# A change to a kernel

A Trainium2 kernel in raw Bass. Each change is traced through the code before it is run; then its result is given, and at the end why.

## The inputs

From the reference program:

~~~python
D_MODEL = 1024
BATCH = 1
SEQ = 1024
DEPTH = 2
DEC_BATCH = 1
DEC_SEQ = 32
PAST_LEN = 512
CHUNK = 64
CONV_W = 4
A_HEADS = 8
A_DK = 128
A_DV = 128
A_QK = A_HEADS * A_DK
A_VW = A_HEADS * A_DV
A_CONV_CH = 2 * A_QK + A_VW
B_HEADS = 16
B_HD = 64
B_W = B_HEADS * B_HD
BAND_CHUNKS = 8
BAND_ROWS = BAND_CHUNKS * CHUNK
MAX_REL = 128
C_HEADS = 8
C_DK = 128
C_DV = 256
C_QK = C_HEADS * C_DK
C_VW = C_HEADS * C_DV
GATE_RANK = 16
GATE_TAU = 16.0
GLA_BLOCK = 16
MEM_LEN = 256
M_HEADS = 4
M_HD = 128
M_W = M_HEADS * M_HD
EPS = 1e-6
L0_SPLITS = (A_CONV_CH, A_HEADS, A_HEADS, A_VW, B_W, B_W, B_W, B_W)
L1_SPLITS = (C_QK, C_QK, C_VW, GATE_RANK, C_VW)
L0_IN = sum(L0_SPLITS)
L1_IN = sum(L1_SPLITS)
kernel_name = 'hybrid_streaming_encoder_step'
~~~

The reference program's inputs, by name, type and shape:

~~~text
x_prompt: float32 [1, 1024, 1024]
x_sample: float32 [1, 32, 1024]
mem_prompt: float32 [1, 256, 1024]
state_l0_gdn_conv: float32 [1, 3, 3072]
state_l0_gdn: float32 [1, 8, 128, 128]
cache_l0_band_k: float32 [1, 512, 16, 64]
cache_l0_band_v: float32 [1, 512, 16, 64]
cache_l0_mem_k: float32 [1, 256, 4, 128]
cache_l0_mem_v: float32 [1, 256, 4, 128]
state_l1_gla: float32 [1, 8, 128, 256]
cache_l1_mem_k: float32 [1, 256, 4, 128]
cache_l1_mem_v: float32 [1, 256, 4, 128]
l0_norm_g: float32 [1024]
l0_w_in: float32 [1024, 8208]
l0_conv_w: float32 [4, 3072]
l0_a_log: float32 [8]
l0_dt_bias: float32 [8]
l0_a_onorm_g: float32 [128]
l0_b_q_g: float32 [64]
l0_b_k_g: float32 [64]
l0_b_rel_bias: float32 [16, 257]
l0_w_out: float32 [2048, 1024]
l0_mnorm_g: float32 [1024]
l0_mem_norm_g: float32 [1024]
l0_w_mkv: float32 [1024, 1024]
l0_mk_g: float32 [128]
l0_w_mq: float32 [1024, 1024]
l0_mq_g: float32 [128]
l0_w_mo: float32 [512, 1024]
l1_norm_g: float32 [1024]
l1_w_in: float32 [1024, 6160]
l1_w_gate_up: float32 [16, 1024]
l1_gate_bias: float32 [1024]
l1_c_onorm_g: float32 [256]
l1_w_out: float32 [2048, 1024]
l1_mnorm_g: float32 [1024]
l1_mem_norm_g: float32 [1024]
l1_w_mkv: float32 [1024, 1024]
l1_mk_g: float32 [128]
l1_w_mq: float32 [1024, 1024]
l1_mq_g: float32 [128]
l1_w_mo: float32 [512, 1024]
~~~

## The kernel

This version passes the check below. Parts that the changes do not touch are left out, as marked.

~~~python
import math
from contextlib import ExitStack
import concourse.bass as bass
from concourse import mybir
F32 = mybir.dt.float32
ACT = mybir.ActivationFunctionType
ALU = mybir.AluOpType
AX = mybir.AxisListType
ds = bass.ds
D = 1024
KD = D // 128
NP, NS = 1024, 32
NTOK = NP + NS
TILES = 9
PAD = TILES * 128
CHUNK = 64
NCH = NP // CHUNK
# ... lines 18 to 23 left out
def wait(eng, sem, value):
    if not isinstance(value, int) or value > 0:
        eng.wait_ge(sem, value)
def semaphores(nc, ctx, prefix):
    made = []
    def sem(name):
        made.append(nc.alloc_semaphore(name=prefix + name))
        return made[-1]
# ... lines 32 to 36 left out
def rows(t):
    return NS if isinstance(t, int) and t == TILES - 1 else 128
# ... lines 39 to 41 left out
def over_tiles(eng, first, second, behind=True):
# ... lines 43 to 50 left out
    with eng.Fori(1, 3) as i:
        two(i)
    both((7, 1, 3, first), (6, 0, 3, second))
# ... lines 54 to 66 stand in the diff
        TP = ctx.enter_context(nc.psum_tensor("turn_TP", [128, 2, KD, 128], F32))
# ... lines 68 to 75 stand in the diff
            @block.sync
            def _(sp):
# ... lines 78 to 89 stand in the diff
                    pe.wait_ge(squared, t + 1)
                    wait(pe, rooted, t - 1)
                    for k in range(KD):
                        mm = pe.matmul(PS[:, t % 2, 0:rows(t)], ones[:, :], sq[:, t % 2, k, 0:rows(t)], start=k == 0, stop=k == KD - 1)
                    mm.then_inc(summed, 1)
                pe.wait_ge(ident_ok, 1)
                pe.wait_ge(consts, 1)
# ... lines 97 to 103 stand in the diff
                    if t:
                        total(t - 1)
# ... lines 106 to 111 stand in the diff
                    act.wait_ge(summed, t + 1)
                    wait(act, h_out, t - 1)
                    act.activation(rs[:, t % 2, 0:r], PS[:, t % 2, 0:r], ACT.Ln, scale=1.0 / D, bias=eps[:, 0:1]).then_inc(rooted, 1)
                    act.wait_ge(rooted, t + 1)
                    act.activation(rs[:, t % 2, 0:r], rs[:, t % 2, 0:r], ACT.Exp, scale=-0.5).then_inc(rs_ok, 1)
# ... lines 117 to 126 stand in the diff
            @block.gpsimd
            def _(pool):
                pool.memset(ident[:, :], 0.0).then_inc(cleared, 1)
# ... lines 130 to 135 stand in the diff
                dve.memset(eps[:, :], EPS).then_inc(consts, 1)
                dve.memset(hT[:, :, NTOK:PAD], 0.0)
                dve.wait_ge(g_ld, 16)
                for t in range(TILES):
                    r = rows(t)
                    dve.wait_ge(copied, t + 1)
                    dve.wait_ge(rs_ok, t + 1)
                    for k in range(KD):
                        mm = dve.scalar_tensor_tensor(hT[:, k, cols(t)], xT[:, k, cols(t)], g[:, k:k + 1], rs[:, t % 2, 0:r],
                                                      ALU.mult, ALU.mult)
                    mm.then_inc(h_out, 1)
H_A = 8
GC = 384
LEVELS = 6
GDN_ORDER = [3, 2, 1, 0]
GDN_COL = [0, 1024, 2048, 3088]
def gdn_weights(W, w_ld, w_in):
# ... lines 153 to 159 stand in the diff
        sem = semaphores(nc, ctx, "gdn_")
        taps = sb("taps", [128, 24, 7])
        tok = sb("tok", [128, H_A, 4, TILES])
# ... lines 163 to 168 left out
        mg = sb("mg", [128, 2, KD])
        mss = sb("mss", [128, 2, 2])
        U = sb("U", [128, 3, 3 + NP + 3 + CHUNK])
# ... lines 172 to 194 stand in the diff
        S = sb("S", [128, 2, 128])
        Ss = sb("Ss", [128, 128])
        Sn = sb("Sn", [128, 128])
        OF = sb("OF", [128, PAD])
# ... lines 199 to 204 left out
        tails = sb("tails", [128, 18])
# ... lines 206 to 208 left out
        X3 = ctx.enter_context(nc.psum_tensor("gdn_X3", [128, 3, 512], F32))
# ... lines 210 to 213 left out
        beta, G, eg, egl, fresh = halves[32:32 + H_A, 0:PAD], halves[0:H_A, PAD:2 * PAD], EG[0:H_A, :], OF[0:H_A, :], line(TT, 0)
        raw7 = conv[0:7, :, :].rearrange("p j n -> p (j n)")[:, 0:3 * 1024]
        ab = P3[:, :, :].rearrange("p c n -> p (c n)")
        pt, px, pb = X3[:, 0, :], X3[:, 1, :], X3[:, 2, :]
        M = [buf[:, 0:KD, :].rearrange("p k n -> p (k n)") for buf in (AT, QK)]
        mT = [[BT, VV], [KR, KE]]
        w_mkv = [w.rearrange("(k p) n -> p k n", p=128) for w, _, _, _ in mem_layers]
        W_mem = [W[:, 2 * x:2 * x + 2, :, :].rearrange("p j k n -> p (j k n)").rearrange("p (k n) -> p k n", k=4) for x in (1, 0)]
        mem_tiles = [[tap[:, 0:1024], U[:, 2, 0:1024]], [zraw[:, 0:1024], sall[:, :, :].rearrange("p h n -> p (h n)")[:, 0:1024]]]
        mem_tiles = [[x.rearrange("p (k n) -> p k n", k=4) for x in two] for two in mem_tiles]
        mem_out = [U[:, 0, 512 * m:512 * m + 512] for m in range(2)]
# ... lines 225 to 231 stand in the diff
        mk_done, mk_out, mk_st = sem("mk_done"), sem("mk_out"), [sem("mk_st0"), sem("mk_st1")]
        gb_ld = sem("gb_ld")
        proj_done, proj_out = sem("proj_done"), sem("proj_out")
        padded, params, conv_step, tails_ok = sem("padded"), sem("params"), sem("conv_step"), sem("tails_ok")
        v_taps, conv_v = sem("v_taps"), sem("conv_v")
        silu_z, silu, eg_ok = sem("silu_z"), sem("silu"), sem("eg_ok")
        k_turn, q_turn, v_turn, tail_out = sem("k_turn"), sem("q_turn"), sem("v_turn"), sem("tail_out")
# ... lines 239 to 250 left out
        ORDER, COL = GDN_ORDER, GDN_COL
# ... lines 252 to 282 left out
        with nc.Block() as block:
            @block.sync
            def _(sp):
                def load_w(n, j, col):
                    sp.dma_start(W[:, j, :, :], w_cols[:, :, ds(col, 128)]).then_inc(w_ld[j], 16)
                def load_gates(n):
                    sp.dma_start(GB[:, 0:CW], gate_rows[ds(n, 1), 0:CW].to_broadcast([128, CW])).then_inc(gb_ld, 16)
                def store_state(h):
                    sp.wait_ge(s_ok, h * N + N)
                    sp.dma_start(state_p[ds(h, 1), :, :].rearrange("o d v -> d (o v)"), S[:, 0, :]).then_inc(st_p, 16)
                    sp.dma_start(state_s[ds(h, 1), :, :].rearrange("o d v -> d (o v)"), Sn[:, :]).then_inc(st_s, 16)
                def store_tails(h):
                    sp.wait_ge(tail_out, h + 1)
                    for j in (1, 2, 0):
                        col = h * 128 + 1024 * j
                        sp.dma_start(conv_p[:, ds(col, 128)], tailsT[3 * j:3 * j + 3, :]).then_inc(st_tail, 16)
                        sp.dma_start(conv_s[:, ds(col, 128)], tailsT[9 + 3 * j:12 + 3 * j, :]).then_inc(st_tail, 16)
                def store_out(h):
# ... lines 301 to 313 stand in the diff
                    store_tails(h)
                sp.wait_ge(wab_ok, 1)
# ... lines 316 to 322 left out
                for m in range(2):
                    sp.dma_start(M[m], mem[128 * m:128 * m + 128, :]).then_inc(ld_mem, 16)
# ... lines 325 to 345 stand in the diff
                def load_mem_t(l, i):
                    sp.dma_start(mem_tiles[l][i], mem_T[l].rearrange("(k p) t -> p k t", p=128)[:, 4 * i:4 * i + 4, :]).then_inc(mt_ld[l][i], 16)
                sp.wait_ge(proj_done, (H_A - 1) * 12 + 6)
# ... lines 349 to 351 left out
                sp.wait_ge(proj_done, H_A * 12)
                load_mem_w(1)
                store_state(H_A - 2)
                sp.wait_ge(tails_ok, H_A * 2)
# ... lines 356 to 361 left out
                def mem_rows(x):
                    l, c = x // 4, x // 2 % 2
                    for m in range(2):
                        sp.wait_ge(mk_out, 2 * (x // 2) + m + 1)
                        sp.dma_start(mem_layers[l][2 + c][128 * m:128 * m + 128, :], mem_out[m]).then_inc(mk_st[m], 16)
# ... lines 367 to 385 left out
            def _(pe):
# ... lines 387 to 424 left out
                def head(h, more, before):
                    steps = project(h + 1) if more else mem_steps()
# ... lines 427 to 513 left out
                    for c in range(N):
                        t, a, P, _ = chunk(c)
                        state = S[:, c % 2, :] if c < NCH else Ss[:, :]
# ... lines 517 to 532 left out
                        pe.matmul(X3[:, 2, 0:128], KZ[:, a, t, :], Ub[:, t % 2, :], start=True, stop=True).then_inc(su_done, 1)
# ... lines 534 to 539 left out
                        fill(FILL["su"])
                        if c in TURN_AT:
                            turn_out(h, TURN_AT[c])
# ... lines 543 to 558 stand in the diff
                for c, (c0, w) in enumerate(BANKS):
                    for k in range(KD):
                        mm = pe.matmul(P3[0:40, c, 0:w], wab[:, k, :], hT[:, k, c0:c0 + w], start=k == 0, stop=k == KD - 1)
                mm.then_inc(ab_done, 1)
                pe.wait_ge(ld_raw, 32)
                for n in range(24):
                    mm = pe.transpose(pt[:, 7 * n:7 * n + 7], raw7[:, 128 * n:128 * n + 128], ident[0:7, 0:7])
                mm.then_inc(taps_done, 1)
# ... lines 567 to 574 stand in the diff
                for q, (row, p0) in enumerate(((G, 0), (beta, 32), (eg, 0), (egl, 0))):
                    for t in range(TILES):
                        c = (q * TILES + t) * H_A
# ... lines 578 to 584 stand in the diff
                head(H_A - 1, False, True)
                turn_out(H_A - 1, 2)
            @block.scalar
            def _(act):
                def proj_copy(n, m):
                    j, (c0, w) = ORDER[m // 3], JOBS[m % 3]
                    act.wait_ge(proj_done, n * 12 + m + 1)
# ... lines 592 to 594 left out
                    else:
# ... lines 596 to 599 left out
                        wait(act, tails_ok, n * 2)
                        dst = U[:, j, 3 + c0:3 + c0 + w]
                        if c0 + w > NP:
# ... lines 603 to 605 left out
                            act.activation(dst, pj[:, m % 2, w:w + NS], ACT.Copy).then_inc(proj_out, 1)
                            return
                    act.activation(dst, pj[:, m % 2, 0:w], ACT.Copy).then_inc(proj_out, 1)
                def mem_copy(i):
                    x, m = i // 2, i % 2
                    act.wait_ge(mk_done, 4 * x + 3 + m)
                    if x == 0:
                        act.wait_ge(conv_step, H_A * 8)
                        act.wait_ge(tails_ok, H_A * 2)
                    else:
                        act.wait_ge(mk_st[m], 16 * x)
                    act.activation(mem_out[m], pj[:, m, :], ACT.Copy).then_inc(mk_out, 1)
                def gates(n, g):
                    act.wait_ge(diffs, n * TILES + 3 * g + 3)
                    act.activation(g3(dec, g), g3(dec, g), ACT.Exp).then_inc(dec_ok, 1)
                def head(h, more, before):
# ... lines 622 to 685 left out
                    for c in range(N):
# ... lines 687 to 690 left out
                        if c % 2 == 0 and c:
                            u = t - 1
                            act.wait_ge(o_add, h * TILES + u + 1)
                            act.activation(VV[:, u, :], OI[:, u, :], ACT.Square, accum_out=oss[:, u:u + 1]).then_inc(o_sq, 1)
# ... lines 695 to 730 left out
                act.wait_ge(a_step, 7)
                act.wait_ge(cleared, 2)
# ... lines 733 to 738 stand in the diff
                act.wait_ge(m_sq, 2)
                act.activation(mss[:, 1, :], mss[:, 0, :], ACT.Ln, scale=1.0 / D, bias=eps[:, 0:1]).then_inc(m_root, 1)
# ... lines 741 to 744 left out
                for m in range(2):
                    act.activation(M[m], M[m], ACT.Copy, scale=mss[:, 1, m:m + 1]).then_inc(m_scaled, 1)
# ... lines 747 to 756 left out
                act.wait_ge(tok_done, 1)
# ... lines 758 to 763 left out
            def _(dve):
# ... lines 765 to 773 left out
                def finish(h, g):
# ... lines 775 to 779 left out
                    dve.scalar_tensor_tensor(OF[:, c0:c0 + w], P3[:, 2, 0:w], onorm[:, 0:1], zs[:, c0:c0 + w],
                                             ALU.mult, ALU.mult).then_inc(o_fin, 1)
                def head(h, more, before):
# ... lines 783 to 788 left out
                        P = slice(64 * a, 64 * a + 64)
                        dve.tensor_copy(cz[P, a, :], tok[P, ds(h, 1), 3, :].rearrange("p o t -> p (o t)")).then_inc(params, 1)
# ... lines 791 to 805 stand in the diff
                            dve.scalar_tensor_tensor(conv[:, j, :], U[:, j, k:k + n], cwc[:, j, k:k + 1], conv[:, j, :],
                                                     ALU.mult, ALU.add).then_inc(conv_step, 1)
                        if x == 0 and before:
# ... lines 809 to 830 left out
                    for g in range(3):
                        dve.wait_ge(qk_done, h * 3 + g + 1)
                        dve.tensor_tensor(g3(QK, g), p3(X3, g), g3(dec, g), ALU.mult).then_inc(qk_ok, 1)
                    for g in range(3):
                        dve.wait_ge(masked, h * 18 + g + 1)
                        dve.tensor_tensor(g3(TT, g), eye, g3(BT, g), ALU.subtract).then_inc(tt_ok, 1)
                    for g in range(3):
                        dve.wait_ge(tt_ok, h * 18 + g + 1)
                        dve.transpose(g3(TM, g), g3(TT, g)).then_inc(tm_ok, 1)
                    dve.wait_ge(rk_ok, h * 2 + 2)
                    for g in range(3):
                        dve.wait_ge(v_turn, h * 4 + (g + 1 if g < 2 else 4))
                        dve.tensor_tensor(g3(VB, g), p3(X3, g), by_token(rk, g), ALU.mult).then_inc(vb_ok, 1)
                    wait(dve, st_tail, h * 96)
                    dve.tensor_copy(tailsT[:, :], X3[0:18, 2, GC:GC + 128]).then_inc(tail_out, 1)
# ... lines 846 to 872 left out
                    for c in range(N):
# ... lines 874 to 892 left out
                        if ends_tile(c):
                            dve.wait_ge(o_done, h * TILES + t + 1)
                            dve.wait_ge(inter_ok, h * N + c + 1)
                            dve.tensor_tensor(OI[:, t, :], OI[:, t, :], P3[:, t % 2, 0:128], ALU.add).then_inc(o_add, 1)
# ... lines 897 to 902 left out
                    mean_square(2)
                    finish(h, 1)
# ... lines 905 to 911 stand in the diff
                    ins.then_inc(d_step, 1)
                    dve.wait_ge(d_step, n[0])
# ... lines 914 to 919 left out
                step(dve.tensor_tensor_scan(G[:, 0:CW], fresh[:, 0:CW], sp_[:, 0:CW], 0.0, ALU.mult, ALU.add))
                step(dve.memset(G[:, CW:PAD], 0.0))
# ... lines 922 to 934 stand in the diff
                places_of = tok[:, :, :, :].rearrange("p h q t -> p q t h")
                by_place = [bank[:, 0:4 * TILES * H_A].rearrange("p (q t h) -> p q t h", q=4, t=TILES) for bank in (px, pb)]
# ... lines 937 to 939 left out
                dve.wait_ge(p_step, 4 + LEVELS)
# ... lines 941 to 943 left out
                head(0, True, False)
# ... lines 945 to 949 left out
            def _(pool):
# ... lines 951 to 958 left out
                pool.memset(U[:, :, NP + 6 + NS:], 0.0).then_inc(padded, 1)
                pool.memset(causal[:, :], 0.0).then_inc(p_step, 1)
                pool.memset(level[:, :, :], 0.0).then_inc(p_step, 1)
                pool.wait_ge(p_step, 2)
                pool.affine_select(out=causal[:, :], in_=causal[:, :], compare_op=ALU.is_ge, fill=NEG, base=0,
                                   pattern=[[1, 128]], channel_multiplier=-1).then_inc(p_step, 1)
                for l in range(LEVELS):
                    v = level[:, l, :].rearrange("p (b u r) -> p b u r", u=2, r=1 << l)[:, :, 1, :]
                    pool.memset(v, 1.0).then_inc(p_step, 1)
                pool.wait_ge(p_step, 3 + LEVELS)
                pool.memset(causal[0:CHUNK, CHUNK:128], NEG).then_inc(p_step, 1)
# ... lines 970 to 1002 left out
                def head(h, more, before):
                    wait(pool, ws_done, h * N)
                    wait(pool, s_ok, h * N)
                    pool.tensor_copy(Ss[:, :], sall[:, ds(h, 1), :].rearrange("p o n -> p (o n)")).then_inc(ss_ok, 1)
                    if before:
                        scale_out(h - 1, 2)
                    pool.wait_ge(params, h * 5 + 4)
                    wait(pool, w_done, h * 3)
                    wait(pool, su_done, h * N)
                    for l in range(LEVELS):
                        if l == 0:
                            for g in range(3):
                                pool.wait_ge(k_rows, h * 3 + g + 1)
                                pool.tensor_tensor(g3(KE, g), g3(KR, g), by_token(cur[:, 1, :], g), ALU.mult).then_inc(ke_ok, 1)
                        elif l == 3:
                            pool.wait_ge(eg_ok, h + 1)
                            pool.wait_ge(silu, h * 6 + 4)
                            for g in range(3):
                                pool.tensor_tensor(WQ[:, 3 * g:3 * g + 3, 1:3, :].rearrange("p t s n -> p t (s n)"),
                                                   act3[:, 0, 384 * g:384 * g + 384].rearrange("p (t n) -> p t n", t=3),
                                                   EG[:, 384 * g:384 * g + 384].rearrange("p (t n) -> p t n", t=3),
                                                   ALU.mult).then_inc(qg_ok, 1)
                        elif l >= 4:
                            a = l - 4
                            for g in range(3):
                                pool.tensor_tensor(g3(KZ[:, a, :, :], g), g3(KR, g), by_token(cz[:, a, :], g), ALU.mult).then_inc(kz_ok, 1)
                        mask = level[:, l, :].unsqueeze(1).broadcast_to([128, 3, 128])
                        for g in range(3):
                            pool.wait_ge(at_ok, h * 3 + g + 1)
                            if l == 1:
                                pool.wait_ge(tt_ok, h * 18 + g + 1)
                            elif l > 1:
                                pool.wait_ge(v_done, h * 15 + 3 * (l - 2) + g + 1)
                            pool.tensor_tensor(g3(BT, g), g3(AT, g), mask, ALU.mult).then_inc(masked, 1)
                    if more:
                        taps_v(h + 1)
                        conv_values(h + 1, range(3))
                    scale_out(h, 0)
                    if more:
                        conv_values(h + 1, range(3, 7))
                    scale_out(h, 1)
# ... lines 1044 to 1061 left out
BAND_COL = [4112, 5136, 7184, 6160]
def band_weights(W, w_ld, w_in):
    w_cols = w_in.rearrange("(k p) n -> p k n", p=128)
    return [(W[:, j, :, :], w_cols[:, :, c:c + 128], w_ld[j]) for j, c in enumerate(BAND_COL)]
def band(nc, ident, ones, eps, hT, W, w_ld, w_in, q_g, k_g, rel_bias, cache_k, cache_v, bias_rows,
         o_dram, k_p, v_p, k_s, v_s, w_out, x_dram, early_ld, late_ld, rest_ld):
    COL = BAND_COL
    w_cols = w_in.rearrange("(k p) n -> p k n", p=128)
    with ExitStack() as ctx:
        def sb(n, shape):
            return ctx.enter_context(nc.sbuf_tensor("band_" + n, shape, F32))
        sem = semaphores(nc, ctx, "band_")
# ... lines 1074 to 1079 left out
        sq = sb("sq", [128, 6, 384])
# ... lines 1081 to 1087 left out
        zs = [sb(f"zs{p}", [128, NTOK]) for p in range(2)]
# ... lines 1089 to 1092 left out
        NS_ = sb("NS", [128, 2, BAND])
# ... lines 1094 to 1107 left out
        rel_ld, g_ld, ck_ld, vc_ld, b_ld = sem("rel_ld"), sem("g_ld"), sem("ck_ld"), sem("vc_ld"), sem("b_ld")
        vec_ok, rows_st, cleared, consts = sem("vec_ok"), sem("rows_st"), sem("cleared"), sem("consts")
        proj_done, proj_out, lns, rs_ok, normed = sem("proj_done"), sem("proj_out"), sem("lns"), sem("rs_ok"), sem("normed")
# ... lines 1111 to 1114 left out
        eo_ld, x_ld, x_st = [sem(f"eo_ld{c}") for c in range(3)], [sem("x_ld0"), sem("x_ld1")], [sem("x_st0"), sem("x_st1")]
        e_done, e_add = sem("e_done"), sem("e_add")
        PARTS_ = [(0, 384), (384, 384), (768, 288)]
        STREAM = ([("q", 0), ("q", 1), ("q", 2), ("k", 0), ("nq", 0), ("nq", 1), ("nq", 2), ("k", 1), ("k", 2), ("z", 0),
# ... lines 1119 to 1141 left out
        with nc.Block() as block:
            @block.sync
            def _(sp):
                def load_w(n, j):
                    sp.dma_start(W[:, j, :, :], w_cols[:, :, ds(n * 128 + COL[j], 128)]).then_inc(w_ld[j], 16)
# ... lines 1147 to 1154 left out
                def follow(n, p, more):
# ... lines 1156 to 1162 left out
                    cols = ds(n * 128, 128)
# ... lines 1164 to 1218 left out
            def _(pe):
# ... lines 1220 to 1265 left out
                def pair(n, p, more):
                    steps = (stream(n + 1, 1 - p) if more else
# ... lines 1268 to 1569 left out
def gla(nc, ident, ones, eps, hT, W, w_ld, w_in, w_up, gate_bias, onorm_g, state_in, o_dram, state_p, state_s,
        w_out, x_dram, early_ld, late_ld, rest_ld):
    w_cols = w_in.rearrange("(k p) n -> p k n", p=128)
    COL = {"q": 0, "k": 1024, "v": 2048, "lr": 4096, "z": 4112}
    with ExitStack() as ctx:
        def sb(n, shape):
            return ctx.enter_context(nc.sbuf_tensor("gla_" + n, shape, F32))
        sem = semaphores(nc, ctx, "gla_")
# ... lines 1578 to 1584 left out
        with ExitStack() as sub:
            wlr = sub.enter_context(nc.sbuf_tensor("gla_wlr", [128, KD, RANK], F32))
            pl = sub.enter_context(nc.psum_tensor("gla_pl", [RANK, 3, 512], F32))
            ld, lr_done, masks, st = sem("ld"), sem("lr_done"), sem("masks"), sem("ld_st")
# ... lines 1589 to 1619 left out
        zs = sb("zs", [128, 2, NTOK])
# ... lines 1621 to 1634 left out
        AT = sb("AT", [128, TILES, 128])
        KT = sb("KT", [128, TILES, 128])
        S = sb("S", [128, 2, DV_C])
# ... lines 1638 to 1655 left out
        eo_ld, x_ld, x_st = [sem(f"eo_ld{c}") for c in range(3)], [sem("x_ld0"), sem("x_ld1")], [sem("x_st0"), sem("x_st1")]
        e_done, e_add = sem("e_done"), sem("e_add")
        proj_done, proj_out, padded, picked, z_ok, v_ok = (sem("proj_done"), sem("proj_out"), sem("padded"), sem("picked"),
# ... lines 1659 to 1678 left out
        def cols(t):
            return slice(128 * t, 128 * t + 128)
        def kept(t):
            return slice(NP, NTOK) if t == TILES - 1 else cols(t)
        with nc.Block() as block:
# ... lines 1684 to 1715 left out
            def _(pe):
# ... lines 1717 to 1734 left out
                def head(h, more):
                    steps = (project(h + 1) if more else
# ... lines 1737 to 1823 left out
            def _(act):
# ... lines 1825 to 1840 left out
                def head(h, more):
# ... lines 1842 to 1918 left out
            def _(dve):
# ... lines 1920 to 1922 left out
                def head(h, more):
# ... lines 1924 to 2012 left out
            def _(pool):
# ... lines 2014 to 2018 left out
                def head(h):
                    wait(pool, g_done, h * 1)
                    wait(pool, y_ok, h * 1)
                    pool.tensor_copy(wgc[:, :], wup[:, ds(h * 128, 128)]).then_inc(picked, 1)
                    pool.tensor_copy(gbc[:, :], gbias[:, ds(h, 1)]).then_inc(picked, 1)
                    wait(pool, s_ok, h * TILES)
                    wait(pool, o_done, h * TILES)
                    pool.tensor_copy(Ss[:, :], sall[:, ds(h, 1), :].rearrange("p o n -> p (o n)")).then_inc(ss_ok, 1)
                    pool.wait_ge(qg_ok, h + 1)
                    pool.wait_ge(fc_ok, h + 1)
                    pool.tensor_tensor(by_chunk(QS), by_chunk(QG), FC[:, 0, :].unsqueeze(2).broadcast_to([128, NC, CHUNK]),
                                       ALU.mult).then_inc(qs_ok, 1)
                    for g in range(3):
                        pool.wait_ge(o_rs, h * 6 + 2 * g + 2)
                        pool.wait_ge(o_out, h * TILES + 3 * g + 3)
                        pool.tensor_tensor(OR[:, 3 * g:3 * g + 3, :], OR[:, 3 * g:3 * g + 3, :],
                                           rs[:, 3 * g:3 * g + 3].unsqueeze(2).broadcast_to([128, 3, DV_C]), ALU.mult).then_inc(o_nrm, 1)
# ... lines 2036 to 2088 left out
def finish_layer(nc, l, ident, ones, eps, hT, Wb, late_ld, rest_ld, w_out, w_mq, w_mo, mnorm_g, mq_g, o_dram,
# ... lines 2090 to 2092 left out
    with ExitStack() as ctx:
        def sb(n, shape):
            return ctx.enter_context(nc.sbuf_tensor(f"fin{l}_{n}", shape, F32))
        sem = semaphores(nc, ctx, f"fin{l}_")
        xT = sb("xT", [128, KD, NTOK])
# ... lines 2098 to 2103 left out
        sq = sb("sq", [128, 2, 384])
# ... lines 2105 to 2136 left out
        wo_ld, k_ld, v_ld, g_ld = sem("wo_ld"), [sem("k_ld0"), sem("k_ld1")], sem("v_ld"), sem("g_ld")
        y_done, x_new, squared, acc_ok = sem("y_done"), sem("x_new"), sem("squared"), sem("acc_ok")
        summed, rooted, rs_ok, h_out = sem("summed"), sem("rooted"), sem("rs_ok"), sem("h_out")
# ... lines 2140 to 2151 left out
        y_turn, y_a, y_d, st = sem("y_turn"), sem("y_a"), sem("y_d"), sem("st")
# ... lines 2153 to 2156 left out
        def cols(t):
            return slice(128 * t, 128 * t + rows(t))
        FIRST, FILL = (4, 4), (3, 3, 2)
        PER = sum(FILL)
        STREAM = [("z", c, h) for c in range(3) for h in range(M_H)]
# ... lines 2162 to 2174 left out
        with nc.Block() as block:
# ... lines 2176 to 2232 left out
            def _(pe):
# ... lines 2234 to 2310 left out
                def stream():
                    for i, (kind, c, x) in enumerate(STREAM):
# ... lines 2313 to 2316 left out
                        else:
                            before, bc, bx = STREAM[i - 2]
# ... lines 2319 to 2346 left out
                steps = stream()
# ... lines 2348 to 2658 left out
            def _(pool):
                for a, (n, c) in enumerate(ADDS):
# ... lines 2661 to 2664 left out
                    pool.tensor_tensor(acc[:, part_of(c)], acc[:, part_of(c)], sq[:, a % 2, 0:w], ALU.add).then_inc(acc_ok, 1)
# ... lines 2666 to 2673 left out
def hybrid_streaming_encoder_step(nc, x_prompt, x_sample, mem_prompt, state_l0_gdn_conv, state_l0_gdn,
# ... lines 2675 to 2680 left out
     s_gdn_conv, s_gdn, s_band_k, s_band_v, s_gla) = outputs
    group = "b l d -> (b l) d"
    state = "b h k v -> (b h) k v"
    def scratch(name, shape):
        return nc.dram_tensor(name, shape, F32).ap()
    o_dram = scratch("o_features", [2048, NTOK])
    gate_rows = scratch("gate_rows", [H_A, PAD])
    mem_T = [scratch(f"mem_features{l}", [D, MEM]) for l in range(2)]
    k_raw = [scratch(f"mem_keys{l}", [MEM, M_H * M_D]) for l in range(2)]
    bias_rows = scratch("bias_rows", [B_H, 768])
    xT = [scratch(f"x_features{i}", [D, NTOK]) for i in range(2)]
    x_in = (x_prompt.rearrange(group), x_sample.rearrange(group))
    y = (y_prompt.rearrange(group), y_sample.rearrange(group))
    with ExitStack() as ctx:
        ident = ctx.enter_context(nc.sbuf_tensor("ident", [128, 128], F32))
        hT = ctx.enter_context(nc.sbuf_tensor("hT", [128, KD, PAD], F32))
        ones = ctx.enter_context(nc.sbuf_tensor("ones", [128, 128], F32))
        eps = ctx.enter_context(nc.sbuf_tensor("eps", [128, 1], F32))
        sem = semaphores(nc, ctx, "w_")
        Wb = ctx.enter_context(nc.sbuf_tensor("Wb", [128, 4 * KD * 128], F32))
        W_head = Wb[:, :].rearrange("p (j k n) -> p j k n", j=4, k=KD)
        gdn_ld, band_ld, gla_ld = ([sem(f"{x}{j}") for j in range(4)] for x in ("gdn", "band", "gla"))
# ... lines 2703 to 2714 stand in the diff
        finish_layer(nc, 0, ident, ones, eps, hT, Wb, late_ld[0], rest_ld[0], l0_w_out, l0_w_mq, l0_w_mo, l0_mnorm_g, l0_mq_g, o_dram,
                     xT[0], xT[1], None, l1_norm_g, k_raw[0], l0_mk_g, mem_kv[0], (flat(cache_l0_mem_k), flat(cache_l0_mem_v)),
                     gla_weights(W_head, gla_ld, l1_w_in))
        gla(nc, ident, ones, eps, hT, W_head, gla_ld, l1_w_in, l1_w_gate_up, l1_gate_bias, l1_c_onorm_g, state_l1_gla.rearrange(state),
            o_dram, p_gla.rearrange(state), s_gla.rearrange(state),
            l1_w_out, xT[1], early_ld[1], late_ld[1], rest_ld[1])
        finish_layer(nc, 1, ident, ones, eps, hT, Wb, late_ld[1], rest_ld[1], l1_w_out, l1_w_mq, l1_w_mo, l1_mnorm_g, l1_mq_g, o_dram,
                     xT[1], None, y, None, k_raw[1], l1_mk_g, mem_kv[1], (flat(cache_l1_mem_k), flat(cache_l1_mem_v)), ())
_INS = ['x_prompt', 'x_sample', 'mem_prompt', 'state_l0_gdn_conv', 'state_l0_gdn', 'cache_l0_band_k',
        'cache_l0_band_v', 'cache_l0_mem_k', 'cache_l0_mem_v', 'state_l1_gla', 'cache_l1_mem_k', 'cache_l1_mem_v',
        'l0_norm_g', 'l0_w_in', 'l0_conv_w', 'l0_a_log', 'l0_dt_bias', 'l0_a_onorm_g', 'l0_b_q_g', 'l0_b_k_g',
# ... lines 2726 to 2747 left out
~~~

## The check

Each version is built for the chip and then run in the instruction-level simulator with its race detector on. The run must end, and the outputs must be finite and agree with the reference within bounds. A version can fail by a data race, a semaphore race, a deadlock, NaN or inf, wrong values, a read of memory that it has not written, or a refusal by the build. The simulator fills memory that was never written with NaN and refuses most reads of bytes that still belong to an earlier tile.

## Change 1, to the kernel above

~~~diff
--- before.py
+++ after.py
@@ -54,13 +54,12 @@
     both((8, 0, 4, first), (7, 1, 3, second))
     second(8, 0, 4)
 MEM, M_H, M_D = 256, 4, 128
-def turn_input(nc, ident, ones, eps, x_in, xT_dram, gain, hT, ahead):
+def turn_input(nc, ident, ones, eps, x_in, xT, gain, hT, ahead):
     with ExitStack() as ctx:
         def sb(n, shape):
             return ctx.enter_context(nc.sbuf_tensor("turn_" + n, shape, F32))
         sem = semaphores(nc, ctx, "turn_")
         xS = sb("xS", [128, TILES, D])
-        xT = sb("xT", [128, KD, NTOK])
         sq = sb("sq", [128, 2, KD, 128])
         rs = sb("rs", [128, 2, 128])
         g = sb("g", [128, KD])
@@ -68,8 +67,8 @@
         PS = ctx.enter_context(nc.psum_tensor("turn_PS", [128, 2, 512], F32))
         g_ld, x_ld = sem("g_ld"), [sem(f"x_ld{t}") for t in range(TILES)]
         cleared, ident_ok, consts = sem("cleared"), sem("ident_ok"), sem("consts")
-        turned, copied, squared, summed, rooted, rs_ok, h_out, st = (sem("turned"), sem("copied"), sem("squared"), sem("summed"),
-                                                                     sem("rooted"), sem("rs_ok"), sem("h_out"), sem("st"))
+        turned, copied, squared, summed, rooted, rs_ok, h_out = (sem("turned"), sem("copied"), sem("squared"), sem("summed"),
+                                                                 sem("rooted"), sem("rs_ok"), sem("h_out"))
         def cols(t):
             return slice(128 * t, 128 * t + rows(t))
         with nc.Block() as block:
@@ -78,12 +77,7 @@
                 for t in range(TILES):
                     src = x_in[1] if t == TILES - 1 else x_in[0][128 * t:128 * t + 128, :]
                     sp.dma_start(xS[0:rows(t), t, :], src).then_inc(x_ld[t], 16)
-                sp.dma_start(g[:, :], gain.rearrange("(k p) -> p k", p=128), allow_slow_non_contiguous=True).then_inc(g_ld, 16)
                 load_ahead(sp, ahead)
-                for t in range(TILES):
-                    sp.wait_ge(copied, t + 1)
-                    sp.dma_start(xT_dram.rearrange("(k p) t -> p k t", p=128)[:, :, cols(t)], xT[:, :, cols(t)]).then_inc(st, 16)
-                sp.wait_ge(st, TILES * 16)
             @block.tensor
             def _(pe):
                 def total(t):
@@ -97,7 +91,7 @@
                 for t in range(TILES):
                     r = rows(t)
                     pe.wait_ge(x_ld[t], 16)
-                    wait(pe, squared, t - 1)
+                    wait(pe, copied, t - 1)
                     for k in range(KD):
                         mm = pe.transpose(TP[:, t % 2, k, 0:r], xS[0:r, t, 128 * k:128 * k + 128], ident[0:r, 0:r])
                     mm.then_inc(turned, 1)
@@ -106,6 +100,7 @@
                 total(TILES - 1)
             @block.scalar
             def _(act):
+                act.dma_start(g[:, :], gain.rearrange("(k p) -> p k", p=128), allow_slow_non_contiguous=True).then_inc(g_ld, 16)
                 act.preload_act_table_set("natural_log_exp_and_others")
                 def root(t):
                     r = rows(t)
@@ -117,10 +112,9 @@
                 act.wait_ge(consts, 1)
                 for t in range(TILES):
                     r = rows(t)
-                    act.wait_ge(turned, t + 1)
-                    act.activation(xT[:, :, cols(t)], TP[:, t % 2, :, 0:r], ACT.Copy).then_inc(copied, 1)
+                    act.wait_ge(copied, t + 1)
                     wait(act, summed, t - 1)
-                    act.activation(sq[:, t % 2, :, 0:r], TP[:, t % 2, :, 0:r], ACT.Square).then_inc(squared, 1)
+                    act.activation(sq[:, t % 2, :, 0:r], xT[:, :, cols(t)], ACT.Square).then_inc(squared, 1)
                     if t:
                         root(t - 1)
                 root(TILES - 1)
@@ -130,6 +124,9 @@
                 pool.wait_ge(cleared, 1)
                 pool.affine_select(out=ident[:, :], in_=ident[:, :], compare_op=ALU.not_equal, fill=1.0,
                                    base=0, pattern=[[-1, 128]], channel_multiplier=1).then_inc(ident_ok, 1)
+                for t in range(TILES):
+                    pool.wait_ge(turned, t + 1)
+                    pool.tensor_copy(xT[:, :, cols(t)], TP[:, t % 2, :, 0:rows(t)]).then_inc(copied, 1)
             @block.vector
             def _(dve):
                 dve.memset(ones[:, :], 1.0)
@@ -153,7 +150,7 @@
     w_cols = w_in.rearrange("(k p) n -> p k n", p=128)
     return [(W[:, j, :, :], w_cols[:, :, GDN_COL[j]:GDN_COL[j] + 128], w_ld[j]) for j in GDN_ORDER]
 def gdn(nc, ident, ones, eps, hT, W, w_ld, w_in, conv_w, conv_state, a_log, dt_bias, onorm_g, state_in,
-        gate_rows, o_dram, conv_p, conv_s, state_p, state_s, mem, mem_layers, mem_T, ahead):
+        gate_rows, o_dram, conv_p, conv_s, state_p, state_s, mem, mem_layers, mem_T, xT, xT_dram, ahead):
     with ExitStack() as ctx:
         def sb(name, shape):
             return ctx.enter_context(nc.sbuf_tensor("gdn_" + name, shape, F32))
@@ -172,23 +169,23 @@
         zraw = sb("zraw", [128, NTOK])
         conv = sb("conv", [128, 3, NP + 3 + CHUNK])
         act3 = sb("act3", [128, 3, PAD])
-        zs = sb("zs", [128, NTOK])
+        zs = xT[:, 7, 0:NTOK]
         GB = sb("GB", [128, PAD])
         EG = sb("EG", [128, PAD])
-        dec = sb("dec", [128, TILES, 128])
+        dec = xT[:, 0, :].rearrange("p (t n) -> p t n", n=128)
         AT = sb("AT", [128, TILES, 128])
         QK = sb("QK", [128, TILES, 128])
         TT = sb("TT", [128, TILES, 128])
-        TM = sb("TM", [128, TILES, 128])
-        BT = sb("BT", [128, TILES, 128])
-        VV = sb("VV", [128, TILES, 128])
-        KR = sb("KR", [128, TILES, 128])
-        KE = sb("KE", [128, TILES, 128])
+        TM = xT[:, 1, :].rearrange("p (t n) -> p t n", n=128)
+        BT = xT[:, 2, :].rearrange("p (t n) -> p t n", n=128)
+        VV = xT[:, 3, :].rearrange("p (t n) -> p t n", n=128)
+        KR = xT[:, 4, :].rearrange("p (t n) -> p t n", n=128)
+        KE = xT[:, 5, :].rearrange("p (t n) -> p t n", n=128)
         KZ = sb("KZ", [128, 2, TILES, 128])
         VB = sb("VB", [128, TILES, 128])
         CU = sb("CU", [128, TILES, 128])
         WQ = sb("WQ", [128, TILES, 4, 64])
-        OI = sb("OI", [128, TILES, 128])
+        OI = xT[:, 6, :].rearrange("p (t n) -> p t n", n=128)
         tap = sb("tap", [128, NP + 3 + CHUNK])
         cwv = sb("cwv", [128, 7])
         Ub = sb("Ub", [128, 2, 128])
@@ -225,7 +222,7 @@
         ld_w, ld_small, ld_raw, ld_state, ld_mem = sem("ld_w"), sem("ld_small"), sem("ld_raw"), sem("ld_state"), sem("ld_mem")
         wab_ok, cleared, ab_done, taps_done, a_step, d_step = (sem("wab_ok"), sem("cleared"), sem("ab_done"), sem("taps_done"),
                                                                sem("a_step"), sem("d_step"))
-        p_step, tok_done, st_g = sem("p_step"), sem("tok_done"), sem("st_g")
+        p_step, tok_done, st_g, x_st, o_padded = sem("p_step"), sem("tok_done"), sem("st_g"), sem("x_st"), sem("o_padded")
         m_sq, m_root, m_rs, m_scaled, m_turn, m_ok, m_st = (sem("m_sq"), sem("m_root"), sem("m_rs"), sem("m_scaled"), sem("m_turn"),
                                                            sem("m_ok"), sem("m_st"))
         mw_ld, mt_ld = [sem("mw_ld0"), sem("mw_ld1")], [[sem(f"mt_ld{l}{i}") for i in range(2)] for l in range(2)]
@@ -301,13 +298,16 @@
                     sp.wait_ge(o_fin, h * 3 + 3)
                     sp.dma_start(o_dram[ds(h * 128, 128), 0:NP], OF[:, 0:NP]).then_inc(st_o, 16)
                     sp.dma_start(o_dram[ds(h * 128, 128), NP:NTOK], OF[:, NP:NTOK]).then_inc(st_o, 16)
-                def head(h, before):
-                    for p, j in enumerate(ORDER):
-                        sp.wait_ge(proj_done, h * 12 + 3 * p + 3)
-                        load_w(h + 1, j, h * 128 + 128 + COL[j])
-                    if before:
-                        store_state(h - 1)
-                        store_out(h - 1)
+                def next_w(h, p):
+                    sp.wait_ge(proj_done, h * 12 + 3 * p + 3)
+                    load_w(h + 1, ORDER[p], h * 128 + 128 + COL[ORDER[p]])
+                def head(h):
+                    for p in range(4):
+                        next_w(h, p)
+                    store_state(h - 1)
+                    store_out(h - 1)
+                    next_inputs(h)
+                def next_inputs(h):
                     sp.wait_ge(eg_ok, h + 1)
                     sp.wait_ge(diffs, h * TILES + TILES)
                     load_gates(h + 1)
@@ -325,21 +325,27 @@
                 for l in range(2):
                     sp.dma_start(mg[:, l, :], mem_layers[l][1].rearrange("(k p) -> p k", p=128),
                                  allow_slow_non_contiguous=True).then_inc(ld_mem, 16)
+                for k in range(KD):
+                    sp.dma_start(xT_dram[128 * k:128 * k + 128, :], xT[:, k, 0:NTOK]).then_inc(x_st, 16)
                 sp.dma_start(sall[:, :, :], state_in.rearrange("h d v -> d h v")).then_inc(ld_state, 16)
+                next_w(0, 0)
+                next_w(0, 1)
                 sp.wait_ge(d_step, 5)
                 sp.dma_start(gate_rows, G).then_inc(st_g, 16)
                 sp.wait_ge(st_g, 16)
-                sp.wait_ge(padded, 2)
+                sp.wait_ge(padded, 1)
                 load_gates(0)
+                next_w(0, 2)
                 sp.wait_ge(m_ok, 8)
                 for l in range(2):
                     for m in range(2):
                         sp.dma_start(mem_T[l].rearrange("(k p) t -> p k t", p=128)[:, :, 128 * m:128 * m + 128],
                                      mT[l][m][:, 0:KD, :]).then_inc(m_st, 16)
+                next_w(0, 3)
                 sp.wait_ge(m_st, 64)
-                head(0, False)
+                next_inputs(0)
                 with sp.Fori(1, H_A - 1) as h:
-                    head(h, True)
+                    head(h)
                 def load_mem_w(x):
                     l, c, kh = x // 4, x // 2 % 2, x % 2
                     sp.dma_start(W_mem[x % 2], w_mkv[l][:, 4 * kh:4 * kh + 4, 512 * c:512 * c + 512]).then_inc(mw_ld[x % 2], 16)
@@ -543,16 +549,16 @@
                     for _ in steps:
                         pass
                 first = project(0)
-                def first_tile():
-                    for _ in range(24):
+                def first_tile(steps=24):
+                    for _ in range(steps):
                         next(first, None)
                 def turn_mem(m):
                     pe.wait_ge(m_scaled, m + 1)
                     for r in range(2):
-                        wait(pe, m_ok, 4 * m + 2 * r)
+                        wait(pe, m_ok, 2 * (2 * m + r - 1))
                         for k in range(4):
                             c = 512 * r + 128 * k
-                            mm = pe.transpose(X3[:, 2, 128 * k:128 * k + 128], M[m][:, c:c + 128], ident[:, :])
+                            mm = pe.transpose(X3[:, 2 - r, 128 * k:128 * k + 128], M[m][:, c:c + 128], ident[:, :])
                         mm.then_inc(m_turn, 1)
                 first_tile()
                 pe.wait_ge(ld_w, 32)
@@ -567,8 +573,9 @@
                 first_tile()
                 first_tile()
                 turn_mem(0)
-                first_tile()
+                first_tile(8)
                 turn_mem(1)
+                first_tile(8)
                 pe.wait_ge(d_step, 6)
                 pe.wait_ge(a_step, 10)
                 pe.wait_ge(m_ok, 8)
@@ -578,7 +585,9 @@
                         bank = pb if p0 else px
                         mm = pe.transpose(bank[:, c:c + H_A], row[:, 128 * t:128 * t + 128], ident[p0:p0 + H_A, p0:p0 + H_A])
                 mm.then_inc(tok_done, 1)
-                pe.wait_ge(padded, 2)
+                first_tile(8)
+                pe.wait_ge(padded, 1)
+                pe.wait_ge(o_padded, 1)
                 head(0, True, False)
                 with pe.Fori(1, H_A - 1) as h:
                     head(h, True, True)
@@ -733,6 +742,7 @@
                 act.activation(beta[:, 0:NTOK], b[:, 0:NTOK], ACT.Exp, scale=-1.0).then_inc(a_step, 1)
                 proj_copy(0, 4)
                 act.wait_ge(ld_mem, 64)
+                act.wait_ge(x_st, KD * 16)
                 for m in range(2):
                     act.activation(mT[m][0][:, 0:KD, :].rearrange("p k n -> p (k n)"), M[m], ACT.Square,
                                    accum_out=mss[:, 0, m:m + 1]).then_inc(m_sq, 1)
@@ -791,15 +801,17 @@
                     dve.wait_ge(params, h * 5 + 1)
                     wait(dve, conv_step, h * 8)
                     dve.tensor_copy(U[:, 0:2, NP + 3:NP + 6], cwc[:, 0:2, 4:7]).then_inc(params, 1)
-                    wait(dve, v_turn, h * 4)
-                    dve.wait_ge(proj_out, h * 12 + 12)
-                    tv = tails[:, :].rearrange("p (k j r) -> p k j r", k=2, j=3)
-                    dve.tensor_copy(tv[:, 0, :, :], U[:, :, NP:NP + 3]).then_inc(tails_ok, 1)
-                    dve.tensor_copy(tv[:, 1, :, :], U[:, :, NP + 3 + NS:NP + 6 + NS]).then_inc(tails_ok, 1)
                     dve.wait_ge(params, h * 5 + 5)
+                    dve.wait_ge(proj_out, h * 12 + 9)
                     n = NP + 3 + CHUNK
                     wait(dve, silu, h * 6)
                     for x, j in enumerate((1, 0)):
+                        if x == 1:
+                            wait(dve, v_turn, h * 4)
+                            dve.wait_ge(proj_out, h * 12 + 12)
+                            tv = tails[:, :].rearrange("p (k j r) -> p k j r", k=2, j=3)
+                            dve.tensor_copy(tv[:, 0, :, :], U[:, :, NP:NP + 3]).then_inc(tails_ok, 1)
+                            dve.tensor_copy(tv[:, 1, :, :], U[:, :, NP + 3 + NS:NP + 6 + NS]).then_inc(tails_ok, 1)
                         dve.tensor_scalar(conv[:, j, :], U[:, j, 0:n], cwc[:, j, 0:1], None, ALU.mult).then_inc(conv_step, 1)
                         for k in range(1, 4):
                             dve.wait_ge(conv_step, h * 8 + 4 * x + k)
@@ -905,7 +917,6 @@
                 dve.memset(wab[:, :, :], 0.0).then_inc(wab_ok, 1)
                 dve.memset(cz[:, :, :], 0.0)
                 dve.memset(Ub[:, :, :], 0.0)
-                dve.memset(OI[64:128, TILES - 1, :], 0.0).then_inc(padded, 1)
                 n = [0]
                 def step(ins):
                     n[0] += 1
@@ -922,13 +933,15 @@
                 last = G[:, :].rearrange("p (c n) -> p c n", n=CHUNK)[:, :, CHUNK - 1:CHUNK].broadcast_to([H_A, PAD // CHUNK, CHUNK])
                 step(dve.tensor_tensor(egl[:, :].rearrange("p (c n) -> p c n", n=CHUNK), last,
                                        G[:, :].rearrange("p (c n) -> p c n", n=CHUNK), ALU.subtract))
+                dve.wait_ge(x_st, KD * 16)
+                dve.memset(OI[64:128, TILES - 1, :], 0.0).then_inc(o_padded, 1)
                 dve.wait_ge(ld_mem, 64)
                 dve.wait_ge(m_sq, 2)
                 for m in range(2):
                     for r in range(2):
                         dve.wait_ge(m_turn, 2 * m + r + 1)
                         for l in range(2):
-                            dve.tensor_tensor(mT[l][m][:, 4 * r:4 * r + 4, :], X3[:, 2, :].rearrange("p (k n) -> p k n", k=4),
+                            dve.tensor_tensor(mT[l][m][:, 4 * r:4 * r + 4, :], X3[:, 2 - r, :].rearrange("p (k n) -> p k n", k=4),
                                               mg[:, l, 4 * r:4 * r + 4].unsqueeze(2).broadcast_to([128, 4, 128]),
                                               ALU.mult).then_inc(m_ok, 1)
                 dve.wait_ge(tok_done, 1)
@@ -2703,12 +2716,13 @@
         early_ld, late_ld = ([[sem(f"{x}{l}{n}") for n in range(4)] for l in range(2)] for x in ("early", "late"))
         rest_ld = [[sem(f"rest{l}{c}") for c in range(3)] for l in range(2)]
         mem_kv = [(flat(p_mem0_k), flat(p_mem0_v)), (flat(p_mem1_k), flat(p_mem1_v))]
-        turn_input(nc, ident, ones, eps, x_in, xT[0], l0_norm_g, hT, gdn_weights(W_head, gdn_ld, l0_w_in))
-        gdn(nc, ident, ones, eps, hT, W_head, gdn_ld, l0_w_in, l0_conv_w, state_l0_gdn_conv.rearrange(group), l0_a_log, l0_dt_bias,
-            l0_a_onorm_g, state_l0_gdn.rearrange(state), gate_rows, o_dram, p_gdn_conv.rearrange(group),
-            s_gdn_conv.rearrange(group), p_gdn.rearrange(state), s_gdn.rearrange(state), mem_prompt.rearrange(group),
-            [(l0_w_mkv, l0_mem_norm_g, k_raw[0], mem_kv[0][1]), (l1_w_mkv, l1_mem_norm_g, k_raw[1], mem_kv[1][1])], mem_T,
-            band_weights(W_head, band_ld, l0_w_in))
+        with nc.sbuf_tensor("x_kept", [128, KD, PAD], F32) as x_kept:
+            turn_input(nc, ident, ones, eps, x_in, x_kept, l0_norm_g, hT, gdn_weights(W_head, gdn_ld, l0_w_in))
+            gdn(nc, ident, ones, eps, hT, W_head, gdn_ld, l0_w_in, l0_conv_w, state_l0_gdn_conv.rearrange(group), l0_a_log, l0_dt_bias,
+                l0_a_onorm_g, state_l0_gdn.rearrange(state), gate_rows, o_dram, p_gdn_conv.rearrange(group),
+                s_gdn_conv.rearrange(group), p_gdn.rearrange(state), s_gdn.rearrange(state), mem_prompt.rearrange(group),
+                [(l0_w_mkv, l0_mem_norm_g, k_raw[0], mem_kv[0][1]), (l1_w_mkv, l1_mem_norm_g, k_raw[1], mem_kv[1][1])], mem_T, x_kept, xT[0],
+                band_weights(W_head, band_ld, l0_w_in))
         band(nc, ident, ones, eps, hT, W_head, band_ld, l0_w_in, l0_b_q_g, l0_b_k_g, l0_b_rel_bias, flat(cache_l0_band_k),
              flat(cache_l0_band_v), bias_rows, o_dram, flat(p_band_k), flat(p_band_v), flat(s_band_k), flat(s_band_v),
              l0_w_out, xT[0], early_ld[0], late_ld[0], rest_ld[0])
~~~

### Trace

1. The diff in order.
- `turn_input` now takes `xT` from the caller instead of allocating it; semaphore `st` goes.
- SP: the gain load `g` moves to the scalar queue, and the per-tile store to `xT_dram` and its final wait go.
- PE: the guard before reusing `TP[:, t % 2]` changes from `squared` to `copied`.
- ACT: the copy `TP` to `xT` goes, and `Square` reads `xT` after `copied`.
- Pool: nine new `tensor_copy` from `TP` into `xT`, incrementing `copied`.
- `gdn`: `zs, dec, TM, BT, VV, KR, KE, OI` become slices 7, 0 to 6 of `xT`; new `x_st`, `o_padded`.
- `gdn` SP: weight loads split by `next_w`, eight stores on `x_st`, `padded` wait 2 becomes 1.
- PE: `first_tile(steps)`, `turn_mem` alternates X3 banks 2 and 1, a wait on `o_padded`.
- ACT and DVE: waits on `x_st`; DVE moves the tails copies into the x == 1 trip; the `OI` memset moves.
- Top level: `x_kept` of [128, 8, 1152] F32 spans both calls.

2. Gain load. `act.dma_start(g...)` increments `g_ld` by 16, and DVE still has `dve.wait_ge(g_ld, 16)`. It is the only increment, and ACT may issue DMAs. The load closes.

3. PE reuse of TP. At t = 0 and 1 the wait values are -1 and 0, so skipped. At t = 2 it waits `copied` >= 1, tile 0 copied out of slot 0; at t = 8 it waits 7, tile 6, the same slot. Is the copy now the only reader of `TP`? Yes, since `Square` reads `xT`. Each slot is KD * 128 * 4 = 4096 bytes, two banks, so slots do not share a bank. The guard is sufficient.

4. ACT. `act.wait_ge(copied, t + 1)` precedes the `Square` of `xT[:, :, cols(t)]`, and `wait(act, summed, t - 1)` protects `sq[:, t % 2]`: at t = 2 it needs 1, total(0) done. At the last tile r = 32 and `cols(8)` is 1024:1056, matching the copied width. DVE also waits `copied` t + 1 before reading `xT`. Ordering is complete, provided that `copied` is incremented.

5. The new producer of `copied` is on Pool:
`pool.wait_ge(turned, t + 1)`
`pool.tensor_copy(xT[:, :, cols(t)], TP[:, t % 2, :, 0:rows(t)]).then_inc(copied, 1)`
Semaphore values run 1 to 9 and the shapes agree, [128, 8, 128] and [128, 8, 32] at the last. What memory does the source lie in? `TP = ctx.enter_context(nc.psum_tensor("turn_TP", [128, 2, KD, 128], F32))`, so the input is PSUM. Is that operand legal for this engine? The Trainium skill's PSUM page says that GpSimd has neither a read nor a write path to PSUM, and that any GpSimd op with a PSUM operand fails the back end's verifier, which says that GPSIMD instructions cannot access PSUM. The instruction names `pool` explicitly, so no engine choice can route it elsewhere. All nine copies, from t = 0, carry the illegal operand. This is met when the kernel is built, before any run.

6. Other Pool work in the printed passing code reads SBUF: `ident`, `U`, `causal`, `sall`, `KR`, `AT`. None of those printed Pool lines names TP, PS, X3 or P3, so this is a new kind of access and not one the earlier version had shown to be accepted.

7. Aliases in `gdn`. PAD = 1152 = 9 * 128, so `xT[:, 0, :]` rearranges to 9 tiles of 128. `mT` uses slices 2 to 5. Could ACT's `Square` into `mT[m][0]` overwrite rows still being stored? `act.wait_ge(x_st, KD * 16)` asks 128, the full count of eight stores of 16, so all have landed. The DVE memset of `OI[64:128, 8, :]` also follows a wait on 128. The writes by DVE to `mT` come after that wait in its queue. `zs`, `dec`, `KR` and `TM` are written in the head code, and PE's `head(0, ...)` follows `o_padded` and `m_ok`; whether each non-PE first writer is behind those stores rests partly on left-out lines.

8. `padded`. The DVE increment is gone; Pool's single `then_inc(padded, 1)` is the printed one, and both waits drop to 1. The removed half is replaced by `o_padded`, which PE awaits at 1. Counts agree.

9. `turn_mem`. Wait values for (m, r) are (0,0): -2, (0,1): 0, (1,0): 2, (1,1): 4. Trip (1,0) rewrites bank 2 after the two DVE reads of (0,0), m_ok = 2. Trip (1,1) rewrites bank 1 after m_ok = 4. DVE reads `X3[:, 2 - r, :]`, the same bank as written. Token transposes into `px` wait m_ok 8. No collision here.

10. Could the new SP order stall? With eight steps to a job, `first_tile` calls total 24 * 3 + 8 * 3 = 96, as 24 * 4 did. `next_w(0, 0)` and `(0, 1)` need jobs 3 and 6, inside the first two full calls. `next_w(0, 2)` needs 9. `next_w(0, 3)` needs 12, after the token transposes, which need m_ok 8, d_step 6 and a_step 10; none of the printed producers waits on SP's later lines. No cycle shows in printed lines.

11. Tails. The x == 0 trip uses j = 1, and ORDER is [3, 2, 1, 0], so `proj_out` at h * 12 + 9 covers it; j = 0 and the tails follow h * 12 + 12. `tails_ok` still rises by 2 per head. This also closes.

12. Weighing. The handshakes changed around the copy are consistent, but the copy itself asks GpSimd to read PSUM. That fault holds on every schedule and comes at the build, ahead of any possible race over the aliased slices. The forecast is that the build refuses the kernel over the Pool `tensor_copy` from `TP`.

Verdict before the run: the build refuses it (chance of passing: 3 in 100).

### Result

The version was refused by the build.

~~~text
ValueError: I-326 (InstTensorCopy): ins[0], tensor 'turn_TP', is in PSUM, which the Pool engine (nc.gpsimd) cannot read or write, and the compiler refuses it. Issue this instruction on nc.vector or nc.scalar, or give it a tensor in SBUF
  line 2759, in kernel: hybrid_streaming_encoder_step(nc, *args, outs)
  line 2720, in hybrid_streaming_encoder_step: turn_input(nc, ident, ones, eps, x_in, x_kept, l0_norm_g, hT, gdn_weights(W_head, gdn_ld, l0_w_in))
  line 121, in turn_input: @block.gpsimd
  line 129, in _: pool.tensor_copy(xT[:, :, cols(t)], TP[:, t % 2, :, 0:rows(t)]).then_inc(copied, 1)
~~~

## Trying a fix

Step 5 found this fault: the refused `ins[0]` is `TP[:, t % 2, :, 0:rows(t)]` of `turn_TP`, at line 129. The copy needs an engine that reads PSUM; `dve` keeps it off `act`. Normalization must trail one tile, because `root(t)` waits for `h_out`.

~~~diff
--- before.py
+++ after.py
@@ -125,7 +125,4 @@
                 pool.affine_select(out=ident[:, :], in_=ident[:, :], compare_op=ALU.not_equal, fill=1.0,
                                    base=0, pattern=[[-1, 128]], channel_multiplier=1).then_inc(ident_ok, 1)
-                for t in range(TILES):
-                    pool.wait_ge(turned, t + 1)
-                    pool.tensor_copy(xT[:, :, cols(t)], TP[:, t % 2, :, 0:rows(t)]).then_inc(copied, 1)
             @block.vector
             def _(dve):
@@ -134,5 +131,5 @@
                 dve.memset(hT[:, :, NTOK:PAD], 0.0)
                 dve.wait_ge(g_ld, 16)
-                for t in range(TILES):
+                def norm(t):
                     r = rows(t)
                     dve.wait_ge(copied, t + 1)
@@ -142,4 +139,10 @@
                                                       ALU.mult, ALU.mult)
                     mm.then_inc(h_out, 1)
+                for t in range(TILES):
+                    dve.wait_ge(turned, t + 1)
+                    dve.tensor_copy(xT[:, :, cols(t)], TP[:, t % 2, :, 0:rows(t)]).then_inc(copied, 1)
+                    if t:
+                        norm(t - 1)
+                norm(TILES - 1)
 H_A = 8
 GC = 384
~~~

The nine copies read PSUM from the vector queue, and `copied` still reaches 9. Before copy t, that queue finishes `norm(t - 2)`, whose `rs_ok` needs only copies through t - 1, so no cycle appears. The build stopped in `turn_input`, so the aliases in `gdn` remain untested; likely left-out first writers of the `xT` slices are the main risk, with space for `x_kept` next. Chance of passing: 80 in 100.

The patched version passed the check.

The run confirms that the vector queue can take the copy out of `TP`; the patched version was not run on a chip. The patch cures the fault, giving up Pool as the copying engine. The reason given above for the trailing is wrong. Normalization must trail because, for every tile but the last, `root(t)` follows the `Square` of tile t + 1, which waits for the copy of that tile. The wait on `h_out` instead forbids putting all nine copies first.

## Why change 1 failed

The deciding rule is that the Pool engine cannot read or write PSUM. It stands both in the message and on the Trainium skill's PSUM page. No semaphore value matters, since the refusal concerns the operand's memory. Before the change ACT, which can read PSUM, made both reads of `TP`, the `ACT.Copy` and the `ACT.Square`, and Pool only prepared `ident` in SBUF.

On a chip. The build refuses this version, so no program exists and nothing reaches a chip.

The trace in hindsight. The forecast was right, and step 5 decided it. One detail is loose: step 6 lists `U` among the buffers that printed Pool work reads, but the printed line `pool.memset(U[:, :, NP + 6 + NS:], 0.0)` only writes it; `U` is in SBUF all the same, so the step's conclusion stands. The recounts hold: 4096 bytes per `TP` slot, 8 * 16 = 128 on `x_st`, 3 * 24 + 3 * 8 = 96 steps, and `turn_mem` wait values -2, 0, 2, 4. Step 10's eight steps to a job rests on the left-out body of `project`, and step 7 leaves some first writers of the aliased slices to left-out lines. The refusal itself tests none of the aliasing, `turn_mem` or weight-load order. The patched version leaves those parts unchanged and passed, which settles them for the simulator only.

To carry over. When a copy or other compute instruction is moved to `nc.gpsimd`, look up where each operand is declared; a source or destination from `psum_tensor` is refused by the build, however well its semaphores are ordered.
